# A change to a kernel

A Trainium2 kernel in Tile. Each change is traced through the code before it is run; then its result is given, and at the end why.

## The inputs

From the reference program:

~~~python
D_MODEL = 1024
BATCH = 1
SEQ = 256
DEPTH = 1
HEAD_DIM = 64
ROT_DIM = HEAD_DIM // 4
ROPE_THETA = 500000.0
NORM_EPS = 1e-6
NSA_HEADS = 8
NSA_KV_GROUPS = 2
NSA_GROUP_SIZE = NSA_HEADS // NSA_KV_GROUPS
CMP_BLOCK = 32
CMP_STRIDE = 16
SEL_BLOCK = 64
SEL_TOPN = 16
WINDOW = 512
NSA_Q_CHUNK = 32
MOBA_HEADS = 8
MOBA_BLOCK = 256
MOBA_TOPK = 3
MOBA_Q_CHUNK = 16
D_FF = 4 * D_MODEL
NSA_WIDTH = NSA_HEADS * HEAD_DIM
KV_WIDTH = NSA_KV_GROUPS * HEAD_DIM
MOBA_WIDTH = MOBA_HEADS * HEAD_DIM
OFF_KV = NSA_WIDTH
OFF_GN = OFF_KV + 6 * KV_WIDTH
OFF_M = OFF_GN + 3 * NSA_HEADS
OFF_GM = OFF_M + 3 * MOBA_WIDTH
IN_WIDTH = OFF_GM + 2 * D_MODEL
kernel_name = "hybrid_nsa_moba_gated_block"
_drawn_inputs = setup_inputs
def setup_inputs(seed: int = 0) -> dict:
    key = jax.random.key(seed)
    ks = jax.random.split(key, 17)
    f32 = jnp.float32
    def nrm(k, shape, fan_in):
        return jax.random.normal(k, shape, f32) * (fan_in ** -0.5)
    def gain(k, shape):
        return 1.0 + 0.01 * jax.random.normal(k, shape, f32)
    L = DEPTH
    return {
        "x": jax.random.normal(ks[0], (BATCH, SEQ, D_MODEL), f32),
        "norm1_g": gain(ks[1], (L, D_MODEL)),
        "w_in": nrm(ks[2], (L, D_MODEL, IN_WIDTH), D_MODEL),
        "cmp_pe_k": 0.02 * jax.random.normal(ks[3], (L, CMP_BLOCK, HEAD_DIM), f32),
        "cmp_pe_v": 0.02 * jax.random.normal(ks[4], (L, CMP_BLOCK, HEAD_DIM), f32),
        "cmp_k_w1": nrm(ks[5], (L, CMP_BLOCK * HEAD_DIM, HEAD_DIM), CMP_BLOCK * HEAD_DIM),
        "cmp_k_w2": nrm(ks[6], (L, HEAD_DIM, HEAD_DIM), HEAD_DIM),
        "cmp_v_w1": nrm(ks[7], (L, CMP_BLOCK * HEAD_DIM, HEAD_DIM), CMP_BLOCK * HEAD_DIM),
        "cmp_v_w2": nrm(ks[8], (L, HEAD_DIM, HEAD_DIM), HEAD_DIM),
        "w_up_nsa": nrm(ks[9], (L, NSA_WIDTH, D_MODEL), NSA_WIDTH),
        "w_up_moba": nrm(ks[10], (L, MOBA_WIDTH, D_MODEL), MOBA_WIDTH),
        "w_out": nrm(ks[11], (L, D_MODEL, D_MODEL), D_MODEL),
        "norm2_g": gain(ks[12], (L, D_MODEL)),
        "w_ff1": nrm(ks[13], (L, D_MODEL, D_FF), D_MODEL),
        "w_ff2": nrm(ks[14], (L, D_FF, D_MODEL), D_FF),
        "norm_f_g": gain(ks[15], (D_MODEL,)),
    }
def setup_inputs(seed=0):
    import zlib
    import numpy as np
    out = dict(_drawn_inputs(seed))
    spreads = {}
    factors = {'norm1_g': 8.0, 'cmp_pe_k': 24.138, 'cmp_pe_v': 64.0, 'norm2_g': 32.715, 'norm_f_g': 32.15}
    for name, (base, spread) in spreads.items():
        noise = np.random.default_rng([zlib.crc32(name.encode()), seed]).standard_normal(out[name].shape)
        drawn = base * np.exp(spread * noise) if base else spread * noise
        out[name] = __import__('jax').numpy.asarray(drawn.astype(out[name].dtype))
    for name, factor in factors.items():
        out[name] = (out[name] * factor).astype(out[name].dtype)
    return out
~~~

## The kernel

This version passes the check below.

~~~python
from contextlib import ExitStack
import concourse.bass as bass
import concourse.tile as tile
from concourse import mybir
from concourse._compat import with_exitstack
from concourse.masks import make_identity
F32 = mybir.dt.float32
F32R = mybir.dt.float32r
AF = mybir.ActivationFunctionType
ALU = mybir.AluOpType
AX = mybir.AxisListType.X
NEG = -3.0e38
EPS = 1e-6
NCMP = 15
CHUNKS = (
    [("kva", i, 1536) for i in range(2)]
    + [("kvb", i, 1632) for i in range(2)]
    + [(s, i, 2048) for s in ("q", "qm", "km", "vm") for i in range(2)]
    + [("gm", i, 2048) for i in range(8)]
    + [("upn", i, 2048) for i in range(2)]
    + [("upm", i, 2048) for i in range(2)]
    + [("wout", i, 2048) for i in range(4)]
    + [("ff1", i, 2048) for i in range(16)]
    + [("ff2", i, 2048) for i in range(16)]
)
NCH = len(CHUNKS)
C_KVB, C_Q, C_QM, C_KM, C_VM, C_GM, C_UPN, C_UPM, C_WOUT, C_FF1, C_FF2 = (
    2, 4, 6, 8, 10, 12, 20, 22, 24, 28, 44)
K_MASK, K_COS, K_SIN, K_CMP, K_BDK, K_BDV, K_N = 0, 128, 160, 192, 222, 252, 380
S_G1, S_G2, S_PE, S_W2, S_N = 0, 8, 16, 48, 176
@with_exitstack
def hybrid_layer(ctx: ExitStack, tc: tile.TileContext, xTd, w, w1c, small, const, gf, out):
    nc = tc.nc
    act, dve, pool, pe = nc.scalar, nc.vector, nc.gpsimd, nc.tensor
    PS = bass.MemoryType.PSUM
    wp = ctx.enter_context(tc.tile_pool(name="wp", bufs=3))
    cp = ctx.enter_context(tc.tile_pool(name="cp", bufs=1))
    ps_acc = ctx.enter_context(tc.tile_pool(name="ps_acc", bufs=3, space=PS))
    ps_y = ctx.enter_context(tc.tile_pool(name="ps_y", bufs=1, space=PS))
    at_stack = ExitStack()
    ap_ = at_stack.enter_context(tc.tile_pool(name="att", bufs=1))
    ps_t = at_stack.enter_context(tc.tile_pool(name="ps_t", bufs=2, space=PS))
    ps_s = at_stack.enter_context(tc.tile_pool(name="ps_s", bufs=1, space=PS))
    ctx.enter_context(tc.manual_schedule())
    def acc_tile():
        return ps_acc.tile([128, 512], F32, name="acc")
    def tp_tile():
        return ps_t.tile([128, 512], F32, name="tp")
    raw, hi, lo = {}, {}, {}
    def raw_tile(c):
        raw[c] = wp.tile([128, 2048], F32, name="raw")
    def load_part(c, i, parts):
        sec, j, n = CHUNKS[c]
        a, b = i * n // parts, (i + 1) * n // parts
        nc.sync.dma_start(raw[c][:, a:b], w[sec][j, :, a:b])
    def load(c):
        if c < NCH:
            raw_tile(c)
            load_part(c, 0, 1)
    def split(c, part, parts=2, which=""):
        if c >= NCH:
            return
        n = CHUNKS[c][2]
        if part == 0 and c not in hi:
            hi[c] = wp.tile([128, 2048], F32R, name="whi")
            lo[c] = wp.tile([128, 2048], F32R, name="wlo")
        a, b = part * n // parts, (part + 1) * n // parts
        if which != "l":
            act.activation(hi[c][:, a:b], raw[c][:, a:b], AF.Copy)
        if which != "h":
            dve.tensor_tensor(lo[c][:, a:b], raw[c][:, a:b], hi[c][:, a:b].bitcast(F32),
                              op=ALU.subtract)
    ident = cp.tile([128, 128], F32, name="ident")
    make_identity(nc, ident)
    mhalf = cp.tile([128, 4], F32, name="mhalf")
    pool.memset(mhalf, -0.5)
    ones = cp.tile([128, 2], F32, name="ones")
    pool.memset(ones, 1.0)
    act.activation(mhalf[:, 2:4], mhalf[:, 0:2], AF.Exp)
    warm = ps_y.tile([128, 512], F32, name="yb")
    for _ in range(17):
        pe.transpose(warm[:, 0:128], ident, ident)
    sm = cp.tile([128, S_N], F32, name="sm")
    kc_ = cp.tile([128, K_N], F32, name="kc")
    w1 = ap_.tile([128, 2, 16, 64], F32, name="w1")
    xsq = ap_.tile([128, 8, 256], F32, name="xsq", tag="early")
    xT = cp.tile([128, 8, 256], F32, name="xT")
    raw_tile(0)
    raw_tile(1)
    for k2 in range(4):
        nc.sync.dma_start(xT[:, 2 * k2:2 * k2 + 2, :], xTd[:, 2 * k2:2 * k2 + 2, :])
        if k2 == 0:
            nc.sync.dma_start(sm[:, 0:16], small[:, 0:16])
        for k in (2 * k2, 2 * k2 + 1):
            load_part(k // 4, k % 4, 4)
    load(2)
    nc.sync.dma_start(sm[:, 16:S_N], small[:, 16:S_N])
    nc.sync.dma_start(kc_, const)
    load(3)
    load(4)
    nc.sync.dma_start(w1, w1c)
    g1, g2 = sm[:, S_G1:S_G1 + 8], sm[:, S_G2:S_G2 + 8]
    pe_sb = sm[:, S_PE:S_PE + 32].rearrange("p (s l) -> p s l", s=2)
    w2 = sm[:, S_W2:S_W2 + 128]
    cmask = kc_[:, K_MASK:K_MASK + 128]
    cos = kc_[:, K_COS:K_COS + 32].rearrange("p (t d) -> p t d", t=2)
    sin = kc_[:, K_SIN:K_SIN + 32].rearrange("p (t d) -> p t d", t=2)
    cmpm = kc_[:, K_CMP:K_CMP + 30].rearrange("p (t i) -> p t i", t=2)
    hTh = cp.tile([128, 8, 256], F32R, name="hTh", tag="actH")
    hTl = cp.tile([128, 8, 256], F32R, name="hTl", tag="actL")
    for kt in range(8):
        act.activation(hTh[:, kt, :], xT[:, kt, :], AF.Copy, scale=g1[:, kt:kt + 1])
        dve.scalar_tensor_tensor(hTl[:, kt, :], xT[:, kt, :], g1[:, kt:kt + 1],
                                 hTh[:, kt, :].bitcast(F32), op0=ALU.mult, op1=ALU.subtract)
        split(kt // 4, kt % 4, 4)
    stat = cp.tile([128, 8], F32, name="stat")
    rstd = cp.tile([128, 2], F32, name="rstd")
    for k2 in range(4):
        v = xT[:, 2 * k2:2 * k2 + 2, :]
        pool.tensor_tensor(xsq[:, 2 * k2:2 * k2 + 2, :], v, v, op=ALU.mult)
        if k2:
            pool.tensor_tensor(xsq[:, 0:2, :], xsq[:, 0:2, :], xsq[:, 2 * k2:2 * k2 + 2, :],
                               op=ALU.add)
    def row_norm():
        tp = tp_tile()
        for t in range(2):
            for k in range(2):
                mm(tp[:, 2 * t:2 * t + 2], xsq[:, k, t * 128:(t + 1) * 128], ones, k == 0, k == 1)
        dve.tensor_scalar(stat[:, 0:2], tp[:, 0:4:2], 1.0 / 1024, EPS, op0=ALU.mult, op1=ALU.add)
        pool.tensor_tensor(rstd, stat[:, 0:2], mhalf[:, 0:2], op=ALU.pow)
    ev = []
    def at(pos, f, *a):
        ev.append((pos, f, a))
    def run_slot(mms):
        n = len(mms)
        es = sorted(ev, key=lambda e: e[0])
        ev.clear()
        j = 0
        for i, m in enumerate(mms):
            while j < len(es) and es[j][0] <= i / n:
                es[j][1](*es[j][2])
                j += 1
            m()
        while j < len(es):
            es[j][1](*es[j][2])
            j += 1
    def mm(o, l, r, start, stop):
        pe.matmul(o, l, r, start=start, stop=stop, skip_group_check=True)
    def mm3(o, lh, ll, rh, rl, first, last):
        return [lambda: mm(o, lh, rh, first, False),
                lambda: mm(o, lh, rl, False, False),
                lambda: mm(o, ll, rh, False, last)]
    def xstat(c, n, accs, kts):
        r = []
        h, l = hi[c], lo[c]
        order = [(t, k) for t in range(2) for k in range(4)]
        if c == 0:
            order.sort(key=lambda e: e[1])
        for t, k in order:
            kt = kts[k]
            if True:
                lh, ll = (a[:, kt, t * 128:(t + 1) * 128] for a in (hTh, hTl))
                r += mm3(accs[t][:, :n], lh, ll, h[:, k * n:(k + 1) * n],
                         l[:, k * n:(k + 1) * n], kt == 0, kt == 7)
        return r
    def wstat(o, c, off, nk, ncol, ah, al, ks=None, first=0, last=None):
        r = []
        last = nk - 1 if last is None else last
        for k in (range(nk) if ks is None else ks):
            a = k * ncol + off
            r += mm3(o, hi[c][:, a:a + 128], lo[c][:, a:a + 128], ah[:, k, :], al[:, k, :],
                     k == first, k == last)
        return r
    def split_events(c, hs, ls):
        for i in range(2):
            at(hs[i], split, c + 2, i, 2, "h")
        for i in range(2):
            at(ls[i], split, c + 2, i, 2, "l")
        at(max(ls) + 0.05, load, c + 5)
    def std_events(c):
        split_events(c, (0.0, 0.45), (0.3, 0.46))
    kva = ap_.tile([128, 2, 128], F32, name="kva")
    kcd = ap_.tile([128, 2, 4, 2, 64], F32, name="kcd")
    kvb = ap_.tile([128, 2, 408], F32, name="kvb")
    vm = ap_.tile([128, 2, 512], F32, name="vm")
    tm = {"kva": kva, "kvb": kvb, "vm": vm}
    def evac_tm(sec, t, acc, n):
        if sec == "kva":
            act.activation(kcd[:, t], acc[:, 0:256].rearrange("p (a d) -> p a d", a=4)[:, :, None, :]
                           .to_broadcast([128, 4, 2, 64]), AF.Copy, scale=rstd[:, t:t + 1])
            acc, n = acc[:, 256:384], 128
        act.activation(tm[sec][:, t, :], acc[:, :n], AF.Copy, scale=rstd[:, t:t + 1])
    def rope(z, nh):
        v = z.rearrange("p t (h d) -> p t h d", d=64)
        b = lambda a: a[:, :, None, :].to_broadcast([128, 2, nh, a.shape[-1]])
        ta = ap_.tile([128, 2, 8, 16], F32, name="ropa")[:, :, :nh, :]
        tb = ap_.tile([128, 2, 8, 16], F32, name="ropb")[:, :, :nh, :]
        for t in range(2):
            bb = lambda a: a[:, t, None, :].to_broadcast([128, nh, a.shape[-1]])
            dve.tensor_tensor(ta[:, t], v[:, t, :, 0:16], bb(cos), op=ALU.mult)
            dve.tensor_tensor(tb[:, t, :, 0:8], v[:, t, :, 8:16], bb(sin[:, :, 0:8]), op=ALU.mult)
            dve.tensor_tensor(tb[:, t, :, 8:16], v[:, t, :, 0:8], bb(sin[:, :, 8:16]), op=ALU.mult)
            dve.tensor_tensor(v[:, t, :, 0:16], ta[:, t], tb[:, t], op=ALU.add)
    def transp_heads(src, dst, evac2):
        for i in range(2):
            tp = tp_tile()
            for j in range(2):
                for t in range(2):
                    pe.transpose(tp[:, j * 256 + t * 128:j * 256 + t * 128 + 128],
                                 src[:, t, (2 * i + j) * 128:(2 * i + j + 1) * 128], ident)
            d = dst[:, 2 * i:2 * i + 2, :].rearrange("p a q -> p (a q)")
            if evac2[i] == "a":
                act.activation(d, tp, AF.Copy)
            else:
                dve.tensor_copy(d, tp)
    def transp_k(src, dst):
        tp = tp_tile()
        for t in range(2):
            pe.transpose(tp[:, t * 128:(t + 1) * 128], src[:, t, :], ident)
        act.activation(dst, tp[:, :256], AF.Copy)
    kE = ap_.tile([128, 2, 16, 30], F32, name="kE")
    bdk = ap_.tile([128, 30], F32, name="bdk")
    bdv = ap_.tile([128, 128], F32, name="bdv")
    gl = ap_.tile([128, 4, 30], F32, name="gl")
    gates = ap_.tile([128, 3, 4, 2, 2], F32, name="gates")
    def cmp_gather(s):
        tp = tp_tile()
        for g in range(2):
            for t in range(2):
                pe.transpose(tp[:, g * 256 + t * 128:g * 256 + t * 128 + 128],
                             kcd[:, t, 2 * s + g].rearrange("p a d -> p (a d)"), ident)
        for l2 in range(2):
            p0 = l2 * 64
            v = tp[p0:p0 + 64].rearrange("p (g i l m) -> p g l i m", g=2, l=8, m=2)
            for lh in range(2):
                ls = slice(lh * 8, (lh + 1) * 8)
                o = kE[p0:p0 + 64, s, ls, :].rearrange("p l (g i) -> p g l i", g=2)
                dve.tensor_tensor(
                    o, v[:, :, :, lh:lh + 15, l2],
                    pe_sb[p0:p0 + 64, s, None, ls, None].to_broadcast([64, 2, 8, 15]),
                    op=ALU.add)
    def cmp_mlp1():
        tp = tp_tile()
        for l in range(16):
            for s in range(2):
                mm(tp[s * 64:(s + 1) * 64, 0:30], w1[:, s, l, :], kE[:, s, l, :], l == 0, l == 15)
        act.activation(gl[:, 0], tp[:, 0:30], AF.Copy)
        dve.tensor_tensor(gl[:, 1], gl[:, 0], gl[:, 0], op=ALU.mult)
        dve.tensor_scalar(gl[:, 1], gl[:, 1], 0.044715, 1.0, op0=ALU.mult, op1=ALU.add)
        dve.tensor_tensor(gl[:, 1], gl[:, 1], gl[:, 0], op=ALU.mult)
        act.activation(gl[:, 2], gl[:, 1], AF.Tanh, scale=0.7978845608028654)
        dve.scalar_tensor_tensor(gl[:, 3], gl[:, 2], 1.0, gl[:, 0], op0=ALU.add, op1=ALU.mult)
    def cmp_mlp2():
        tk = tp_tile()
        mm(tk[:, 0:30], w2[0:64, :], gl[0:64, 3, :], True, True)
        dve.tensor_tensor(bdk, tk[:, 0:30], kc_[:, K_BDK:K_BDK + 30], op=ALU.mult)
        tv = tp_tile()
        mm(tv[0:30, 0:128], gl[64:128, 3, :], w2[64:128, :], True, True)
        dve.tensor_tensor(bdv[0:30, :], tv[0:30, 0:128], kc_[0:30, K_BDV:K_BDV + 128],
                          op=ALU.mult)
    def gate_evac():
        for t in range(2):
            g = kvb[:, t, 384:408].rearrange("p (b q h) -> p b q h", b=3, q=4)
            act.activation(gates[:, :, :, t, :], g, AF.Tanh, scale=0.5)
        f = gates.rearrange("p b q t h -> p (b q t h)")
        dve.tensor_scalar(f, f, 1.0, 0.5, op0=ALU.add, op1=ALU.mult)
    qT = ap_.tile([128, 4, 256], F32, name="qT")
    qrT = ap_.tile([128, 4, 256], F32, name="qrT")
    qmT = ap_.tile([128, 4, 256], F32, name="qmT")
    kmT = ap_.tile([128, 4, 256], F32, name="kmT")
    ksT = ap_.tile([128, 256], F32, name="ksT")
    kwT = ap_.tile([128, 256], F32, name="kwT")
    pcs = ap_.tile([128, 4, 2, 2, NCMP], F32, name="pcs")
    pcT = ap_.tile([32, 4, 256], F32, name="pcT")
    st4 = ap_.tile([128, 4, 16], F32, name="st4")
    def cmp_scores():
        tp = tp_tile()
        for p in range(4):
            for t in range(2):
                o = (p * 2 + t) * 30
                mm(tp[:, o:o + 30], qT[:, p, t * 128:(t + 1) * 128], bdk, True, True)
        s4 = tp[:, 0:240].rearrange("p (q t h i) -> p q t h i", q=4, t=2, h=2)
        for t in range(2):
            dve.tensor_tensor(pcs[:, :, t], s4[:, :, t],
                              cmpm[:, t, None, None, :].to_broadcast([128, 4, 2, NCMP]), op=ALU.add)
        s = pcs.rearrange("p q t h i -> p (q t h) i")
        dve.tensor_reduce(st4[:, 0], s, op=ALU.max, axis=AX)
        dve.tensor_scalar(st4[:, 0], st4[:, 0], -1.0e30, None, op0=ALU.max)
        dve.tensor_tensor(s, s, st4[:, 0, :, None].to_broadcast([128, 16, NCMP]), op=ALU.subtract)
        act.activation(s, s, AF.Exp, scale=0.125)
        dve.tensor_reduce(st4[:, 1], s, op=ALU.add, axis=AX)
        dve.tensor_scalar(st4[:, 1], st4[:, 1], 1.0e-30, None, op0=ALU.max)
        dve.reciprocal(st4[:, 2], st4[:, 1])
        dve.tensor_tensor(st4[:, 3], st4[:, 2], gates[:, 0].rearrange("p q t h -> p (q t h)"),
                          op=ALU.mult)
        dve.tensor_tensor(s, s, st4[:, 3, :, None].to_broadcast([128, 16, NCMP]), op=ALU.mult)
    def cmp_probs_t():
        for i in range(2):
            tp = tp_tile()
            for j in range(2):
                for t in range(2):
                    o = j * 256 + t * 128
                    pe.transpose(tp[0:30, o:o + 128],
                                 pcs[:, 2 * i + j, t].rearrange("p h i -> p (h i)"), ident)
            act.activation(pcT[0:30, 2 * i:2 * i + 2, :].rearrange("p a q -> p (a q)"),
                           tp[0:30, :], AF.Copy)
    yTh = {m: ap_.tile([128, 4, 256], F32R, name=f"yTh{m}") for m in "nm"}
    yTl = {m: ap_.tile([128, 4, 256], F32R, name=f"yTl{m}") for m in "nm"}
    UNITS = [("n", p, b) for p in range(4) for b in (1, 2)] + [("m", p, 0) for p in range(4)]
    U = {}
    def u_scores(u):
        kind, p, b = UNITS[u]
        qs = qrT if kind == "n" else qmT
        kk = (ksT if b == 1 else kwT) if kind == "n" else kmT[:, p]
        S = ps_s.tile([128, 2, 512], F32, name="S")
        for q0, a, n in ((128, 128, 256), (0, 0, 128)):
            for j in range(2):
                r = slice(j * 64, (j + 1) * 64)
                mm(S[:, j, a:a + n], qs[r, p, q0:q0 + 128], kk[r, 0:n], True, True)
        d = {"S": S, "P": ap_.tile([128, 2, 384], F32, name="P", bufs=2),
             "st": ap_.tile([128, 4, 4], F32, name="ust", bufs=2)}
        U[u] = d
    def u_max(u):
        S, st = U[u]["S"], U[u]["st"]
        for j in range(2):
            v = S[:, j, :].rearrange("p (a b) -> p a b", a=4)[:, 0:3:2, :]
            dve.tensor_tensor(v, v, cmask[:, None, :].to_broadcast([128, 2, 128]), op=ALU.add)
        dve.tensor_reduce(st[:, 0, 0:2], S[:, :, 0:128], op=ALU.max, axis=AX)
        dve.tensor_reduce(st[:, 0, 2:4], S[:, :, 128:384], op=ALU.max, axis=AX)
        dve.tensor_scalar(st[:, 1], st[:, 0], -0.125, None, op0=ALU.mult)
    def u_exp(u):
        S, st, P = U[u]["S"], U[u]["st"], U[u]["P"]
        for t, a, b in ((0, 0, 128), (1, 128, 384)):
            for j in range(2):
                i = t * 2 + j
                act.activation(P[:, j, a:b], S[:, j, a:b], AF.Exp, scale=0.125,
                               bias=st[:, 1, i:i + 1], accum_out=st[:, 2, i:i + 1])
    def u_norm(u):
        kind, p, b = UNITS[u]
        st, P = U[u]["st"], U[u]["P"]
        dve.tensor_scalar(st[:, 2], st[:, 2], 1.0e-30, None, op0=ALU.max)
        dve.reciprocal(st[:, 3], st[:, 2])
        if kind == "n":
            dve.tensor_tensor(st[:, 3], st[:, 3], gates[:, b, p].rearrange("p t h -> p (t h)"),
                              op=ALU.mult)
        for t, a, c in ((0, 0, 128), (1, 128, 384)):
            for j in range(2):
                i = t * 2 + j
                dve.tensor_scalar(P[:, j, a:c], P[:, j, a:c], st[:, 3, i:i + 1], None,
                                  op0=ALU.mult)
    def u_trans(u):
        P = U[u]["P"]
        PT = ap_.tile([128, 2, 384], F32, name="PT", bufs=2)
        U[u]["PT"] = PT
        for j in range(2):
            tp = tp_tile()
            for src, dst in ((0, 0), (128, 128), (256, 256)):
                pe.transpose(tp[:, dst:dst + 128], P[:, j, src:src + 128], ident)
            if j == 0:
                act.activation(PT[:, j], tp[:, 0:384], AF.Copy)
            else:
                dve.tensor_copy(PT[:, j], tp[:, 0:384])
    ybank = ps_y.tile([128, 512], F32, name="yb").rearrange("p (a q) -> p a q", a=2)
    def u_pv(u):
        kind, p, b = UNITS[u]
        PT = U[u]["PT"]
        y = ybank[:, p % 2]
        first = kind == "m"
        if kind == "n" and b == 1:
            mm(y, bdv[0:30, :], pcT[0:30, p, :], True, False)
        for t, n0 in ((0, 0), (1, 128)):
            for j in range(2):
                if kind == "n":
                    v = kvb[:, t, b * 128 + j * 64:b * 128 + (j + 1) * 64]
                else:
                    v = vm[:, t, (2 * p + j) * 64:(2 * p + j + 1) * 64]
                rhs = PT[:, j, 0:256] if t == 0 else PT[:, j, 256:384]
                mm(y[j * 64:(j + 1) * 64, n0:256], v, rhs, first and t == 0,
                   t == 1 and (kind == "m" or b == 2))
    def u_yevac(u):
        kind, p, b = UNITS[u]
        if kind == "n" and b == 1:
            return
        y = ybank[:, p % 2]
        act.activation(yTh[kind][:, p, :], y, AF.Copy)
        dve.tensor_tensor(yTl[kind][:, p, :], y, yTh[kind][:, p, :].bitcast(F32), op=ALU.subtract)
    def unit_events(s):
        u = s - 8
        if 0 <= u < 12:
            at(0.02, u_scores, u)
            at(0.03, u_max, u)
            at(0.34, u_exp, u)
            at(0.38, u_norm, u)
        if 1 <= u <= 12:
            at(0.25 if u < 12 else 0.1, u_trans, u - 1)
            at(0.8, u_pv, u - 1)
            at(0.9, u_yevac, u - 1)
    groups = [("kva", 0, 384), ("kvb", C_KVB, 408), ("q", C_Q, 512), ("qm", C_QM, 512),
              ("km", C_KM, 512), ("vm", C_VM, 512)]
    for sec, c0, n in groups:
        if sec in ("q", "qm", "km"):
            tm[sec] = ap_.tile([128, 2, 512], F32, name="qtm", bufs=2)
        accs = [acc_tile(), acc_tile()]
        for i in range(2):
            c = c0 + i
            if c == 1:
                split_events(c, (0.6, 0.9), (0.7, 1.1))
                at(0.4, row_norm)
            elif c == 2:
                split_events(c, (0.0, 0.3), (0.5, 0.8))
                at(0.3, cmp_gather, 0)
                at(0.55, cmp_gather, 1)
                at(0.7, rope, kva, 2)
            else:
                std_events(c)
            unit_events(c)
            if c == 3:
                at(0.3, transp_k, kva, ksT)
                at(0.6, cmp_mlp1)
            if c == 4:
                at(0.2, gate_evac)
                at(0.3, rope, kvb[:, :, 0:128], 2)
                at(0.4, cmp_mlp2)
            if c == 5:
                at(0.3, transp_k, kvb[:, :, 0:128], kwT)
            if c == 6:
                at(0.4, transp_heads, tm["q"], qT, "ad")
                at(0.6, rope, tm["q"], 8)
            if c == 7:
                at(0.1, cmp_scores)
                at(0.5, transp_heads, tm["q"], qrT, "ad")
            if c == 8:
                at(0.35, cmp_probs_t)
                at(0.3, rope, tm["qm"], 8)
            if c == 9:
                at(0.25, transp_heads, tm["qm"], qmT, "ad")
            if c == 10:
                at(0.3, rope, tm["km"], 8)
            if c == 11:
                at(0.25, transp_heads, tm["km"], kmT, "ad")
            if i == 1:
                at(0.5, evac_tm, sec, 0, accs[0], n)
                at(1.0, evac_tm, sec, 1, accs[1], n)
            run_slot(xstat(c, n, accs, range(4 * i, 4 * i + 4)))
    sgs = [ap_.tile([128, 8, 256], F32, name="sga", tag="early"),
           ap_.tile([128, 8, 256], F32, name="sgb")]
    rb = ap_.tile([128, 256], F32, name="rb")
    def rstd_rows():
        tp = tp_tile()
        for t in range(2):
            pe.transpose(tp[:, t * 128:(t + 1) * 128], rstd[:, t:t + 1].to_broadcast([128, 128]),
                         ident)
        act.activation(rb, tp[:, 0:256], AF.Copy)
    def gm_evac(i, acc):
        v = sgs[i // 4][:, 2 * (i % 4):2 * (i % 4) + 2, :]
        dve.tensor_tensor(v, acc.rearrange("p (a q) -> p a q", a=2),
                          rb[:, None, :].to_broadcast([128, 2, 256]), op=ALU.mult)
        act.activation(v, v, AF.Tanh, scale=0.5)
    prev = []
    for i in range(8):
        c = C_GM + i
        std_events(c)
        unit_events(c)
        if i == 0:
            at(0.4, rstd_rows)
        for f, a in prev:
            at(0.5, f, *a)
        acc = acc_tile()
        run_slot(wstat(acc[:, 0:256], c, 0, 8, 256, hTh, hTl)
                 + wstat(acc[:, 256:512], c, 128, 8, 256, hTh, hTl))
        prev = [(gm_evac, (i, acc))]
    mxh = cp.tile([128, 8, 256], F32R, name="mxh", tag="actH")
    mxl = cp.tile([128, 8, 256], F32R, name="mxl", tag="actL")
    def upn_evac(m2, acc):
        v = sgs[0][:, 2 * m2:2 * m2 + 2, :].rearrange("p a q -> p (a q)")
        dve.scalar_tensor_tensor(v, v, 1.0, acc, op0=ALU.add, op1=ALU.mult)
    def upm_evac(m2, acc):
        va = sgs[0][:, 2 * m2:2 * m2 + 2, :].rearrange("p a q -> p (a q)")
        vb = sgs[1][:, 2 * m2:2 * m2 + 2, :].rearrange("p a q -> p (a q)")
        h = mxh[:, 2 * m2:2 * m2 + 2, :].rearrange("p a q -> p (a q)")
        l = mxl[:, 2 * m2:2 * m2 + 2, :].rearrange("p a q -> p (a q)")
        dve.scalar_tensor_tensor(vb, vb, 1.0, acc, op0=ALU.add, op1=ALU.mult)
        dve.tensor_tensor(va, va, vb, op=ALU.add)
        act.activation(h, va, AF.Copy, scale=0.5)
        dve.scalar_tensor_tensor(l, va, 0.5, h.bitcast(F32), op0=ALU.mult, op1=ALU.subtract)
    for sec, c0, kind, evac in (("upn", C_UPN, "n", upn_evac), ("upm", C_UPM, "m", upm_evac)):
        for i in range(2):
            c = c0 + i
            lo_pos = (0.1, 0.1) if kind == "n" or i == 0 else (0.6, 0.6)
            split_events(c, (0.0, 0.0), lo_pos)
            unit_events(c)
            for f, a in prev:
                at(0.02, f, *a)
            mms, accs = [], [acc_tile(), acc_tile()]
            for q in range(2):
                for m in range(2):
                    mms += wstat(accs[q][:, m * 256:(m + 1) * 256], c, (2 * q + m) * 128, 4, 512,
                                 yTh[kind], yTl[kind])
            at(0.52, evac, 2 * i, accs[0])
            run_slot(mms)
            prev = [(evac, (2 * i + 1, accs[1]))]
    def two_blocks(c, ah, al, late=8):
        if late < 8:
            outs = [acc_tile()[:, 0:256] for _ in range(2)]
            whole = None
            order = [range(late), range(late, 8)]
        else:
            whole = acc_tile()
            outs = [whole[:, 0:256], whole[:, 256:512]]
            order = [range(8)]
        mms = []
        for ks in order:
            for m in range(2):
                mms += wstat(outs[m], c, m * 128, 8, 256, ah, al, ks=ks, last=7)
        return mms, outs, whole
    x1T = xT
    FB = {}
    def open_ff():
        at_stack.close()
        FB["p"] = ctx.enter_context(tc.tile_pool(name="ff", bufs=1))
        FB["o"] = ctx.enter_context(tc.tile_pool(name="ps_o", bufs=1, space=PS))
        p = FB["p"]
        FB["h2h"] = p.tile([128, 8, 256], F32R, name="h2h")
        FB["h2l"] = p.tile([128, 8, 256], F32R, name="h2l")
        FB["sqh"] = p.tile([128, 32, 256], F32R, name="sqh")
        FB["sql"] = p.tile([128, 32, 256], F32R, name="sql")
        FB["gfb"] = p.tile([128, 1024], F32, name="gfb")
        FB["x1"] = p.tile([128, 2, 1024], F32, name="x1")
        FB["scr"] = p.tile([128, 1024], F32, name="fscr")
        FB["fst"] = p.tile([128, 24], F32, name="fst")
    def wout_evac(i, outs):
        for m in range(2):
            k = 2 * i + m
            dve.tensor_tensor(x1T[:, k, :], xT[:, k, :], outs[m], op=ALU.add)
            act.activation(FB["h2h"][:, k, :], x1T[:, k, :], AF.Copy, scale=g2[:, k:k + 1])
            dve.scalar_tensor_tensor(FB["h2l"][:, k, :], x1T[:, k, :], g2[:, k:k + 1],
                                     FB["h2h"][:, k, :].bitcast(F32), op0=ALU.mult,
                                     op1=ALU.subtract)
    for i in range(4):
        c = C_WOUT + i
        split_events(c, (0.0, 0.1), (0.3, 0.3))
        for f, a in prev:
            at(0.02, f, *a)
        if i == 1:
            at(0.01, open_ff)
            at(0.9, lambda: act.dma_start(FB["gfb"], gf[None, :].to_broadcast([128, 1024])))
        mms, outs, _ = two_blocks(c, mxh, mxl, 6 if i == 0 else 8)
        run_slot(mms)
        prev = [(wout_evac, (i, outs))]
    def ff1_evac(i, outs, whole):
        r = FB["p"].tile([128, 2, 256], F32, name="ur", bufs=2)
        rf = r.rearrange("p a q -> p (a q)")
        h, l = (FB[n][:, 2 * i:2 * i + 2, :].rearrange("p a q -> p (a q)") for n in ("sqh", "sql"))
        if whole is None:
            for m in range(2):
                act.activation(r[:, m], outs[m], AF.Relu)
        else:
            act.activation(rf, whole, AF.Relu)
        dve.tensor_tensor(rf, rf, rf, op=ALU.mult)
        act.activation(h, rf, AF.Copy)
        dve.tensor_tensor(l, rf, h.bitcast(F32), op=ALU.subtract)
    def x1_rows(k2):
        yb = ps_y.tile([128, 512], F32, name="yb")
        v = yb.rearrange("p (t d) -> p t d", t=2)
        for t in range(2):
            for m in range(2):
                pe.transpose(v[:, t, m * 128:(m + 1) * 128],
                             x1T[:, 2 * k2 + m, t * 128:(t + 1) * 128], ident)
        act.activation(FB["x1"][:, :, k2 * 256:(k2 + 1) * 256], v, AF.Copy)
    def rstd2():
        fst = FB["fst"]
        for t in range(2):
            act.activation(FB["scr"], FB["x1"][:, t, :], AF.Square, accum_out=fst[:, t:t + 1])
        dve.tensor_scalar(fst[:, 2:4], fst[:, 0:2], 1.0 / 1024, EPS, op0=ALU.mult, op1=ALU.add)
        dve.reciprocal(fst[:, 4:6], fst[:, 2:4])
    for i in range(16):
        c = C_FF1 + i
        std_events(c)
        for f, a in prev:
            at(0.02, f, *a)
        if 2 <= i < 6:
            at(0.3, x1_rows, i - 2)
        if i == 7:
            at(0.3, rstd2)
        mms, outs, whole = two_blocks(c, FB["h2h"], FB["h2l"], 6 if i == 0 else 8)
        run_slot(mms)
        prev = [(ff1_evac, (i, outs, whole))]
    ops = [[FB["o"].tile([128, 512], F32, name=f"o{t}{n}") for n in range(2)] for t in range(2)]
    fst, x1, scr = FB["fst"], FB["x1"], FB["scr"]
    xo = FB["p"].tile([128, 2, 1024], F32, name="xo")
    def ff2_mms(i, t, n):
        c = C_FF2 + i
        r = []
        for k in range(2):
            kt = 2 * i + k
            lh, ll = (FB[a][:, kt, t * 128:(t + 1) * 128] for a in ("sqh", "sql"))
            a = k * 1024 + n * 512
            r += mm3(ops[t][n], lh, ll, hi[c][:, a:a + 512], lo[c][:, a:a + 512],
                     kt == 0, kt == 31)
        return r
    def final(t, n):
        s = slice(n * 512, (n + 1) * 512)
        v = xo[:, t, s]
        st = fst[:, 8 + 4 * t:12 + 4 * t]
        dve.scalar_tensor_tensor(v, ops[t][n], fst[:, 4 + t:5 + t], x1[:, t, s],
                                 op0=ALU.mult, op1=ALU.add)
        act.activation(scr[:, s], v, AF.Square, scale=1.0 / 32, accum_out=st[:, n:n + 1])
        dve.tensor_tensor(v, v, FB["gfb"][:, s], op=ALU.mult)
        if n == 0:
            dve.tensor_scalar(st[:, 2:3], st[:, 0:1], EPS, None, op0=ALU.add)
            return
        dve.tensor_tensor(st[:, 3:4], st[:, 1:2], st[:, 2:3], op=ALU.add)
        pool.tensor_tensor(st[:, 3:4], st[:, 3:4], mhalf[:, 0:1], op=ALU.pow)
        rows = out[t * 128:(t + 1) * 128, :]
        act.activation(xo[:, t, 0:512], xo[:, t, 0:512], AF.Copy, scale=st[:, 3:4])
        nc.scalar.dma_start(rows[:, 0:512], xo[:, t, 0:512])
        dve.tensor_scalar(v, v, st[:, 3:4], None, op0=ALU.mult)
        nc.sync.dma_start(rows[:, s], v)
    for i in range(15):
        std_events(C_FF2 + i)
        for f, a in prev:
            at(0.02, f, *a)
        prev = []
        if i < 14:
            run_slot([m for t in range(2) for n in range(2) for m in ff2_mms(i, t, n)])
        else:
            for k, (t, n) in enumerate(((0, 0), (0, 1), (1, 0))):
                at(0.25 * k + 0.26, final, t, n)
            run_slot([m for t in range(2) for n in range(2)
                      for m in ff2_mms(14, t, n) + ff2_mms(15, t, n)])
    final(1, 1)
def _blocks(a, rows, cols):
    R, C = a.shape
    a = a.reshape(R // rows, rows // 128, 128, C // cols, cols)
    a = a.transpose(3, 0, 2, 1, 4)
    return a.reshape(-1, 128, rows // 128 * cols)
def _layout(np, inp):
    f = np.float32
    win = np.asarray(inp["w_in"])[0]
    c = np.ascontiguousarray
    kv = win[:, 512:1280].reshape(1024, 6, 128)
    gn = win[:, 1280:1304].reshape(1024, 2, 4, 3).transpose(0, 3, 2, 1).reshape(1024, 24)
    q = win[:, 0:512].reshape(1024, 2, 4, 64).transpose(0, 2, 1, 3).reshape(1024, 512)
    m = win[:, 1304:2840].reshape(1024, 3, 512)
    gm = win[:, 2840:]
    upn = np.asarray(inp["w_up_nsa"])[0].reshape(2, 4, 64, 1024).transpose(1, 0, 2, 3)
    d = {
        "kva": _blocks(np.concatenate([kv[:, 0], kv[:, 1], kv[:, 2]], 1), 512, 384),
        "kvb": _blocks(np.concatenate([kv[:, 4], kv[:, 3], kv[:, 5], gn], 1), 512, 408),
        "q": _blocks(q, 512, 512),
        "qm": _blocks(m[:, 0], 512, 512),
        "km": _blocks(m[:, 1], 512, 512),
        "vm": _blocks(m[:, 2], 512, 512),
        "gm": _blocks(gm, 1024, 256),
        "upn": _blocks(upn.reshape(512, 1024), 512, 512),
        "upm": _blocks(np.asarray(inp["w_up_moba"])[0], 512, 512),
        "wout": _blocks(np.asarray(inp["w_out"])[0], 1024, 256),
        "ff1": _blocks(np.asarray(inp["w_ff1"])[0], 1024, 256),
        "ff2": _blocks(np.asarray(inp["w_ff2"])[0], 256, 1024),
    }
    w1 = np.stack([np.asarray(inp[n])[0].reshape(16, 128, 64).transpose(1, 0, 2)
                   for n in ("cmp_k_w1", "cmp_v_w1")], 1)
    cols = [np.asarray(inp[n])[0].reshape(8, 128).T for n in ("norm1_g", "norm2_g")]
    cols += [np.asarray(inp[n])[0].reshape(16, 128).T for n in ("cmp_pe_k", "cmp_pe_v")]
    w2 = np.concatenate([np.asarray(inp[n])[0] for n in ("cmp_k_w2", "cmp_v_w2")], 0)
    cols += [w2, w2]
    small = np.concatenate(cols, 1)
    t = np.arange(256)
    inv = (500000.0 ** (-np.arange(0, 16, 2) / 16.0)).astype(f)
    ang = (t.astype(f)[:, None] * inv[None, :]).astype(np.float64)
    cos, sin = np.cos(ang).astype(f), np.sin(ang).astype(f)
    rows = lambda a: a.reshape(2, 128, -1).transpose(1, 0, 2).reshape(128, -1)
    r = np.arange(128)
    con = np.zeros((128, K_N), f)
    con[:, K_MASK:K_MASK + 128] = np.where(r[None, :] <= r[:, None], 0.0, NEG)
    con[:, K_COS:K_COS + 32] = rows(np.concatenate([cos, cos], 1))
    con[:, K_SIN:K_SIN + 32] = rows(np.concatenate([-sin, sin], 1))
    end = np.arange(NCMP) * 16 + 31
    con[:, K_CMP:K_CMP + 30] = rows(np.where(end[None, :] <= t[:, None], 0.0, NEG).astype(f))
    con[:, K_BDK:K_BDK + 30] = 0.5 * (r[:, None] // 64 == np.arange(30)[None, :] // 15)
    con[:30, K_BDV:K_BDV + 128] = 0.5 * (np.arange(30)[:, None] // 15 == r[None, :] // 64)
    return ({k: c(v) for k, v in d.items()}, c(w1), c(small), con,
            c(np.asarray(inp["norm_f_g"])),
            c(np.asarray(inp["x"])[0].T.reshape(8, 128, 256).transpose(1, 0, 2)))
def kernel(**inputs):
    import numpy as np
    import concourse.bacc as bacc
    from concourse.bass_utils import run_bass_kernel_spmd
    nc = bacc.Bacc("TRN2", target_bir_lowering=False, num_devices=1)
    w, w1, small, con, gf, xT = _layout(np, inputs)
    arrays = {}
    def ext(name, a):
        arrays[f"in_{name}_dram"] = a
        return nc.dram_tensor(f"in_{name}_dram", a.shape, F32, kind="ExternalInput").ap()
    aps = {k: ext(k, v) for k, v in w.items()}
    args = [ext("xT", xT), aps, ext("w1", w1), ext("small", small), ext("const", con), ext("gf", gf)]
    out = nc.dram_tensor("out_0_dram", (256, 1024), F32, kind="ExternalOutput").ap()
    with tile.TileContext(nc) as tc:
        hybrid_layer(tc, *args, out)
    r = run_bass_kernel_spmd(nc, [arrays], core_ids=[0])
    return r.results[0]["out_0_dram"].reshape(1, 256, 1024)
~~~

## The check

Each version is built for the chip and then run in the instruction-level simulator with its race detector on. The run must end, and the outputs must be finite and agree with the reference within bounds. A version can fail by a data race, a semaphore race, a deadlock, NaN or inf, wrong values, a read of memory that it has not written, or a refusal by the build. The simulator fills memory that was never written with NaN and refuses most reads of bytes that still belong to an earlier tile. Tile gives a tile its slot at its first write; tiles of one tag take their slots in the order in which the code first writes them, while other ready work may be reordered; a deadlock over slots is found when the kernel is built.

## Change 1, to the kernel above

~~~diff
--- before.py
+++ after.py
@@ -118,14 +118,14 @@
     for k2 in range(4):
         v = xT[:, 2 * k2:2 * k2 + 2, :]
         pool.tensor_tensor(xsq[:, 2 * k2:2 * k2 + 2, :], v, v, op=ALU.mult)
-        if k2:
-            pool.tensor_tensor(xsq[:, 0:2, :], xsq[:, 0:2, :], xsq[:, 2 * k2:2 * k2 + 2, :],
-                               op=ALU.add)
+        if k2 == 1:
+            pool.tensor_tensor(xsq[:, 0:2, :], xsq[:, 0:2, :], xsq[:, 2:4, :], op=ALU.add)
+    dve.tensor_tensor(xsq[:, 4:6, :], xsq[:, 4:6, :], xsq[:, 6:8, :], op=ALU.add)
     def row_norm():
         tp = tp_tile()
         for t in range(2):
-            for k in range(2):
-                mm(tp[:, 2 * t:2 * t + 2], xsq[:, k, t * 128:(t + 1) * 128], ones, k == 0, k == 1)
+            for k in (0, 1, 4, 5):
+                mm(tp[:, 2 * t:2 * t + 2], xsq[:, k, t * 128:(t + 1) * 128], ones, k == 0, k == 5)
         dve.tensor_scalar(stat[:, 0:2], tp[:, 0:4:2], 1.0 / 1024, EPS, op0=ALU.mult, op1=ALU.add)
         pool.tensor_tensor(rstd, stat[:, 0:2], mhalf[:, 0:2], op=ALU.pow)
     ev = []
@@ -175,8 +175,10 @@
         for i in range(2):
             at(hs[i], split, c + 2, i, 2, "h")
         for i in range(2):
-            at(ls[i], split, c + 2, i, 2, "l")
-        at(max(ls) + 0.05, load, c + 5)
+            if ls[i] <= 1:
+                at(ls[i], split, c + 2, i, 2, "l")
+        if ls[1] <= 1:
+            at(max(ls) + 0.05, load, c + 5)
     def std_events(c):
         split_events(c, (0.0, 0.45), (0.3, 0.46))
     kva = ap_.tile([128, 2, 128], F32, name="kva")
@@ -403,9 +405,15 @@
         accs = [acc_tile(), acc_tile()]
         for i in range(2):
             c = c0 + i
-            if c == 1:
-                split_events(c, (0.6, 0.9), (0.7, 1.1))
-                at(0.4, row_norm)
+            if c == 0:
+                at(0.6, load, 5)
+            elif c == 1:
+                at(0.75, row_norm)
+                for k in range(4):
+                    at(0.76, split, 2, k, 4)
+                for k in range(4):
+                    at(1.1, split, 3, k, 4)
+                at(1.2, load, 6)
             elif c == 2:
                 split_events(c, (0.0, 0.3), (0.5, 0.8))
                 at(0.3, cmp_gather, 0)
@@ -439,7 +447,7 @@
             if c == 11:
                 at(0.25, transp_heads, tm["km"], kmT, "ad")
             if i == 1:
-                at(0.5, evac_tm, sec, 0, accs[0], n)
+                at(1.0 if c == 1 else 0.5, evac_tm, sec, 0, accs[0], n)
                 at(1.0, evac_tm, sec, 1, accs[1], n)
             run_slot(xstat(c, n, accs, range(4 * i, 4 * i + 4)))
     sgs = [ap_.tile([128, 8, 256], F32, name="sga", tag="early"),
@@ -486,11 +494,15 @@
     for sec, c0, kind, evac in (("upn", C_UPN, "n", upn_evac), ("upm", C_UPM, "m", upm_evac)):
         for i in range(2):
             c = c0 + i
-            lo_pos = (0.1, 0.1) if kind == "n" or i == 0 else (0.6, 0.6)
-            split_events(c, (0.0, 0.0), lo_pos)
+            if c == C_UPN:
+                split_events(c, (0.3, 0.3), (0.4, 0.4))
+            elif c < C_UPM + 1:
+                split_events(c, (0.0, 0.0), (0.1, 0.1))
+            else:
+                split_events(c, (0.0, 0.0), (9, 9))
             unit_events(c)
             for f, a in prev:
-                at(0.02, f, *a)
+                at(0.3 if c == C_UPN else 0.02, f, *a)
             mms, accs = [], [acc_tile(), acc_tile()]
             for q in range(2):
                 for m in range(2):
@@ -538,7 +550,11 @@
                                      op1=ALU.subtract)
     for i in range(4):
         c = C_WOUT + i
-        split_events(c, (0.0, 0.1), (0.3, 0.3))
+        if i == 0:
+            for k in range(2):
+                at(0.03, split, c + 1, k, 2, "l")
+            at(0.04, load, c + 4)
+        split_events(c, (0.0, 0.1), (0.5, 0.5) if i == 0 else (0.3, 0.3))
         for f, a in prev:
             at(0.02, f, *a)
         if i == 1:
@@ -585,50 +601,62 @@
         mms, outs, whole = two_blocks(c, FB["h2h"], FB["h2l"], 6 if i == 0 else 8)
         run_slot(mms)
         prev = [(ff1_evac, (i, outs, whole))]
-    ops = [[FB["o"].tile([128, 512], F32, name=f"o{t}{n}") for n in range(2)] for t in range(2)]
+    PARTS = {0: [(0, 0, 512), (0, 512, 512)],
+             1: [(1, 0, 512), (1, 512, 256), (1, 768, 256)]}
+    ops = {p: FB["o"].tile([128, 512], F32, name=f"o{p[0]}_{p[1]}")
+           for p in PARTS[0] + PARTS[1][:2]}
+    ops[PARTS[1][2]] = ps_y.tile([128, 512], F32, name="yb")
     fst, x1, scr = FB["fst"], FB["x1"], FB["scr"]
     xo = FB["p"].tile([128, 2, 1024], F32, name="xo")
-    def ff2_mms(i, t, n):
+    xg = xT.rearrange("p a q -> p (a q)").rearrange("p (t d) -> p t d", t=2)
+    def ff2_mms(i, p):
         c = C_FF2 + i
+        t, c0, n = p
         r = []
         for k in range(2):
             kt = 2 * i + k
             lh, ll = (FB[a][:, kt, t * 128:(t + 1) * 128] for a in ("sqh", "sql"))
-            a = k * 1024 + n * 512
-            r += mm3(ops[t][n], lh, ll, hi[c][:, a:a + 512], lo[c][:, a:a + 512],
+            a = k * 1024 + c0
+            r += mm3(ops[p][:, 0:n], lh, ll, hi[c][:, a:a + n], lo[c][:, a:a + n],
                      kt == 0, kt == 31)
         return r
-    def final(t, n):
-        s = slice(n * 512, (n + 1) * 512)
-        v = xo[:, t, s]
-        st = fst[:, 8 + 4 * t:12 + 4 * t]
-        dve.scalar_tensor_tensor(v, ops[t][n], fst[:, 4 + t:5 + t], x1[:, t, s],
+    def final_a(p, j):
+        t, c0, n = p
+        s = slice(c0, c0 + n)
+        st = fst[:, 8 + 6 * t:14 + 6 * t]
+        dve.scalar_tensor_tensor(xo[:, t, s], ops[p][:, 0:n], fst[:, 4 + t:5 + t], x1[:, t, s],
                                  op0=ALU.mult, op1=ALU.add)
-        act.activation(scr[:, s], v, AF.Square, scale=1.0 / 32, accum_out=st[:, n:n + 1])
-        dve.tensor_tensor(v, v, FB["gfb"][:, s], op=ALU.mult)
-        if n == 0:
-            dve.tensor_scalar(st[:, 2:3], st[:, 0:1], EPS, None, op0=ALU.add)
-            return
-        dve.tensor_tensor(st[:, 3:4], st[:, 1:2], st[:, 2:3], op=ALU.add)
-        pool.tensor_tensor(st[:, 3:4], st[:, 3:4], mhalf[:, 0:1], op=ALU.pow)
+        act.activation(scr[:, s], xo[:, t, s], AF.Square, scale=1.0 / 32, accum_out=st[:, j:j + 1])
+        dve.tensor_tensor(xg[:, t, s], xo[:, t, s], FB["gfb"][:, s], op=ALU.mult)
+        if j == 0:
+            dve.tensor_scalar(st[:, 3:4], st[:, 0:1], EPS, None, op0=ALU.add)
+        else:
+            dve.tensor_tensor(st[:, 3:4], st[:, j:j + 1], st[:, 3:4], op=ALU.add)
+    def final_b(t):
+        st = fst[:, 8 + 6 * t:14 + 6 * t]
+        pool.tensor_tensor(st[:, 4:5], st[:, 3:4], mhalf[:, 0:1], op=ALU.pow)
         rows = out[t * 128:(t + 1) * 128, :]
-        act.activation(xo[:, t, 0:512], xo[:, t, 0:512], AF.Copy, scale=st[:, 3:4])
-        nc.scalar.dma_start(rows[:, 0:512], xo[:, t, 0:512])
-        dve.tensor_scalar(v, v, st[:, 3:4], None, op0=ALU.mult)
-        nc.sync.dma_start(rows[:, s], v)
+        dve.tensor_scalar(xg[:, t, 512:1024], xg[:, t, 512:1024], st[:, 4:5], None, op0=ALU.mult)
+        nc.sync.dma_start(rows[:, 512:1024], xg[:, t, 512:1024])
+        act.activation(xg[:, t, 0:512], xg[:, t, 0:512], AF.Copy, scale=st[:, 4:5])
+        nc.scalar.dma_start(rows[:, 0:512], xg[:, t, 0:512])
+    order = PARTS[0] + PARTS[1]
     for i in range(15):
         std_events(C_FF2 + i)
         for f, a in prev:
             at(0.02, f, *a)
         prev = []
         if i < 14:
-            run_slot([m for t in range(2) for n in range(2) for m in ff2_mms(i, t, n)])
+            run_slot([m for p in order for m in ff2_mms(i, p)])
         else:
-            for k, (t, n) in enumerate(((0, 0), (0, 1), (1, 0))):
-                at(0.25 * k + 0.26, final, t, n)
-            run_slot([m for t in range(2) for n in range(2)
-                      for m in ff2_mms(14, t, n) + ff2_mms(15, t, n)])
-    final(1, 1)
+            at(0.23, final_a, PARTS[0][0], 0)
+            at(0.43, final_a, PARTS[0][1], 1)
+            at(0.46, final_b, 0)
+            at(0.64, final_a, PARTS[1][0], 0)
+            at(0.83, final_a, PARTS[1][1], 1)
+            run_slot([m for p in order for m in ff2_mms(14, p) + ff2_mms(15, p)])
+    final_a(PARTS[1][2], 2)
+    final_b(1)
 def _blocks(a, rows, cols):
     R, C = a.shape
     a = a.reshape(R // rows, rows // 128, 128, C // cols, cols)
~~~

### Trace

1. The hunks in order.
 - Square sum: `xsq[:, 4:6]` is now summed with `xsq[:, 6:8]` on VectorE, and `row_norm` contracts slices 0, 1, 4, 5.
 - `split_events`: low splits and the load are skipped for positions above 1.
 - Chunks 0 and 1: `load(5)`, `row_norm`, split 2, split 3 and `load(6)` move (tags `raw`, `whi`, `wlo`, three slots each).
 - `evac_tm` of `kva`, t = 0, moves from 0.5 to 1.0.
 - Up projections: chunk 20 splits at 0.3/0.4 and runs `gm_evac` at 0.3; chunk 23 passes `(9, 9)`.
 - Chunk 24 gets the low split of 25 and `load(28)`; its own low split moves to 0.5.
 - Second FF: five output parts, one in the `yb` bank; `xg` is a view of `xT`; `final` becomes `final_a` and `final_b`.

2. Square sum. GpSimd writes squares to 0:2, then 2:4, adds 2:4 into 0:2, then writes squares to 4:6 and 6:8. VectorE then runs `dve.tensor_tensor(xsq[:, 4:6, :], xsq[:, 4:6, :], xsq[:, 6:8, :], op=ALU.add)`. Are all eight slices counted once? Slices 0, 1 hold 0+2, 1+3; slices 4, 5 hold 4+6, 5+7. The matmul loop starts at `k == 0` and stops at `k == 5`, so four terms cover eight slices. Both VectorE inputs start at partition 0, so they share a quadrant.

3. Is the VectorE add ordered with GpSimd's writes? Both go through the tile `xsq`, and Tile makes the wait. GpSimd needs only `xT`, whose DMAs do not wait on VectorE, so there is no cycle. The two column groups of `tp` share a bank, and the second `start` clears bits over the bank; the Trainium skill's PSUM page says bits and not data are cleared, and group t = 0 has already had its last matmul. Closed.

4. `load(5)` at 0.6 of chunk 0 now comes before any `split(2)`. With raw slots holding 0, 1, 2, can it deadlock? Sync order is load 2, load 3, load 4, `w1`, load 5. Load 3 needs raw 0's release and load 4 raw 1's; both come from the `kt` loop, which is also written after those loads. Load 5 needs raw 2's release, from `at(0.76, split, 2, k, 4)`. Those ACT and VectorE instructions need raw 2, loaded ahead of load 5, and slot three of `whi` and `wlo`. Nothing they need sits behind load 5 on sync: `xT`, `sm`, constants and `w1` are all earlier. First-write order remains 3, 4, 5. No cycle.

5. Are splits present when used? `run_slot(xstat(...))` for chunk 1 uses `hi[1]` from the opening loop. Split 2 runs at 0.76 of slot 1, in quarters of 1632 / 4 = 408 columns covering 0 to 1632. Split 3 at 1.1 runs in the trailing loop of `run_slot`; its slot is that of `hi[0]`, last read in slot 0. Load 6 at 1.2 uses raw 3, whose splits were just emitted. Slot 2 then calls `split_events(2, ...)`: split 4 into the slot of chunk 1, and load 7. The chain 5, 6, 7 has no gap.

6. `row_norm` at 0.75 writes `rstd` before both `evac_tm` calls at 1.0. The `kva` accumulators occupy two of three slots; `kvb` first writes its second accumulator in slot 2, after the evacuations. `cmp_gather` reads `kcd` in slot 2, also later.

7. Chunk 20. `gm_evac(7)` at 0.3 reads the last gm accumulator, while the two new accumulators use the other slots: gm 5 and gm 6 were evacuated by slot 19. It writes `sgs[1]` columns 6:8, first needed by `upm_evac`. Split 22 finishes at 0.4, before slot 22, and load 25 follows at 0.45. `u_pv(11)` at 0.8 and its evacuation at 0.9 precede the `upm` reads of slot 22.

8. Chunk 23 with `(9, 9)`: high halves of 25 are split and both tiles are made; low halves and load 28 are skipped. Does anybody write `lo[25]`? Slot 24 has `at(0.03, split, c + 1, k, 2, "l")` for k = 0, 1, followed by `at(0.04, load, c + 4)` = load 28. `c not in hi` is not reached anew, so the same tile is filled. Slot 25 is the first reader. Events in slot 24: 0.0 high of 26, 0.02 `upm_evac`, 0.03 low of 25, 0.04 load 28, 0.1 high of 26, 0.5 low of 26, 0.55 load 29. First writes to `wlo` are 25 then 26, in order. `lo[25]` takes the slot of `lo[22]`, and `lo[26]` that of `lo[23]`; both have finished readers. Raw holds 25, 26, 27 until load 28. No hole and no double load.

9. In slot 24 the `late=6` order reads `mxh` slices 6 and 7 after 36 of 48 matmuls; `upm_evac(3)` is issued at index 1. Slices 4 and 5 come from 0.52 of slot 23. Good.

10. PSUM in the second FF: `ps_acc` 3 + `ps_y` 1 + four `ps_o` tiles = 8 banks, exactly the chip's eight. The fifth part takes the single `yb` slot. Its earlier tiles: `ybank`, last read in slot 20, and four `x1_rows` tiles, last read by ACT in FF1 trip 5. The new tile is first written in FF2 trip 0. Does any later `yb` follow? None.

11. Columns: part widths 512, 512 for t = 0 and 512, 256, 256 for t = 1 cover 1024 each. Weight offset `k * 1024 + c0` ends at 1024 + 768 + 256 = 2048 at most. Each part has its own bank, so a `start` at kt = 0 does not clear another group's bits. Trip 0, trip 7 and trips 14/15 give kt 0, 14 and 28..31, with stop at 31.

12. Last slot: each part has 2 chunks × 2 × 3 = 12 matmuls, 60 in all. Parts end at 0.2, 0.4, 0.6, 0.8, 1.0; `final_a` runs at 0.23, 0.43, 0.64, 0.83 and after the slot. `final_b(0)` at 0.46 follows both t = 0 parts. `hi[59]` was split in slot 57.

13. Are `xg` writes harmful? `xg` is 2 × 1024 over `xT`'s 2048 columns. `xT` is also `x1T`, last read by `x1_rows(3)` in FF1; the residual in `final_a` comes from `FB["x1"]`. `final_b` reads every `xg` column after `final_a` wrote it.

14. Statistics: `st` spans 8:14 and 14:20 of 24 columns. Column 3 starts as st0 + EPS, then adds st1 and, for t = 1, st2; column 4 takes the power on GpSimd from SBUF operands. Columns 0..2 do not overlap 3 or 4. `final_a` has one PSUM input, `ops[p]`, as the skill's PSUM page requires of VectorE. Output halves 0:512 and 512:1024 are both stored for each t.

15. Weighing: no step left a fault. The riskiest new access is the read of `lo[25]` after its split was removed from slot 23; `at(0.03, split, c + 1, k, 2, "l")` closes it. Next is the early `load(5)`, freed by the splits at 0.76 that wait on nothing behind it. The forecast is a pass.

Verdict before the run: it passes the check (chance of passing: 92 in 100).

### Result

The version passed the check.

## Why change 1 passed

A near version read memory that it had not written, or went out of bounds:

~~~text
RuntimeError: Attempt to read data for sbuf tensor rstd_174 (id: 26) accessed memory that's uninitialized
~~~

From that version to this one (the hunks that bear on the fault; 5 others are left out):

~~~diff
--- before.py
+++ after.py
@@ -446,5 +448,5 @@
                 at(0.25, transp_heads, tm["km"], kmT, "ad")
             if i == 1:
-                at(0.5, evac_tm, sec, 0, accs[0], n)
+                at(1.0 if c == 1 else 0.5, evac_tm, sec, 0, accs[0], n)
                 at(1.0, evac_tm, sec, 1, accs[1], n)
             run_slot(xstat(c, n, accs, range(4 * i, 4 * i + 4)))
~~~

The easiest place to break was the order of `rstd`. Slot 1 issues 24 matmuls. The change moves `at(0.4, row_norm)` to `at(0.75, row_norm)`, so `row_norm`, the only writer of `rstd`, is issued before matmul index 18. The `kva` evacuation for t = 0 stood at 0.5, before index 12, and reads `scale=rstd[:, t:t + 1]`.

No hunk listed as bearing on the fault touches the 0.75 line, so the near version has it too; it keeps `at(0.5, evac_tm, sec, 0, accs[0], n)`. Its message names `rstd_174` as uninitialized. The reading instruction is not named; likely it is the first activation of `evac_tm`, which writes `kcd`. The passing line is `at(1.0 if c == 1 else 0.5, evac_tm, ...)`. `run_slot` sorts events by position, so both evacuations follow `row_norm`.

The deciding rule comes from the code and the message: Tile orders a read after writes already traced, and here the read was traced before any write existed. In the kernel before the change, `row_norm` at 0.4 protected the 0.5 evacuation.

The other risks also close. The low halves of chunk 25, skipped by `(9, 9)`, are filled at 0.03 of slot 24, before slot 25 reads them. The eight banks are 3 + 1 + 4.

On a chip. No chip run of this version is shown, and a pass in the simulator leaves that open.

The trace in hindsight. The forecast was right. Step 6 decided it: "`row_norm` at 0.75 writes `rstd` before both `evac_tm` calls at 1.0" is the very order that the near version lacked. Step 15 ranked `lo[25]` as riskiest, while the near failure lay at `rstd`.

Step 8 is false in "`c not in hi` is not reached anew": `split(25, 0, 2, "l")` has `part == 0`, so the test is evaluated again. It gives False because slot 23 already made `hi[25]`, and the same tile is filled as the step concludes. Step 10's list of earlier `yb` tiles leaves out `warm`, which the opening transposes write and nothing reads; its conclusion stands.

The result settles, at the build and in the simulator, the slot order of the early `load(5)`, the shared `yb` bank and the `xg` view of `xT`.

To carry over. When a hand-scheduled producer is moved to a later event position, compare its new position with every event that reads its tile; here `row_norm` at 0.75 meant that the first `kva` evacuation could not stay at 0.5, and the change puts it at 1.0.
